# Two-layer hybrid SSD, linear and softmax attention with dense FFN and MoE

A Trainium2 kernel in Tile, and a series of changes to it. Each change is traced through the code, then its result is given.

The kernel runs two `mixers` layers over 272 tokens, the first followed by a dense FFN and the second by an eight-expert MoE. Projection weights arrive as thirteen `w_in` windows per layer, loaded by `wload` into the three slots of pool `wa`. In the projections and the dense FFN, TensorE multiplies with weights split into high and low F32R parts. VectorE and ScalarE evacuate PSUM and, with GPSIMD, run the scans, norms and activations. Inside a layer, the Python generators `gla`, `blocks`, `ssd`, the gates and the attention streams are interleaved round by round by `together`, which fixes the code order. Tile supplies the semaphores and hands out slots: tiles of one tag take their slots in code order, and a slot passes on only after its earlier tile has been read.

## The inputs

The reference program's inputs, by name, type and shape:

~~~text
x: float32 [1, 256, 1024]
meta_tokens: float32 [16, 1024]
rel_bias: float32 [32, 4]
norm_mix_w: float32 [2, 1024]
norm_ffn_w: float32 [2, 1024]
w_in: float32 [2, 1024, 2856]
ssd_conv_w: float32 [2, 5, 768]
ssd_conv_b: float32 [2, 768]
ssd_dt_bias: float32 [2, 2, 4]
ssd_a_log: float32 [2, 2, 4]
ssd_d: float32 [2, 4]
ssd_norm_w: float32 [2, 256]
gla_gate_w2: float32 [2, 2, 16, 128]
gla_gate_b: float32 [2, 2, 128]
gla_norm_w: float32 [2, 64]
swa_sink: float32 [2, 4]
gqa_q_norm_w: float32 [2, 64]
gqa_k_norm_w: float32 [2, 64]
w_out: float32 [2, 1024, 1024]
ffn_w_gate: float32 [1, 1024, 2816]
ffn_w_up: float32 [1, 1024, 2816]
ffn_w_down: float32 [1, 2816, 1024]
moe_router: float32 [1, 1024, 8]
moe_w_gate: float32 [1, 8, 1024, 3584]
moe_w_up: float32 [1, 8, 1024, 3584]
moe_w_down: float32 [1, 8, 3584, 1024]
final_norm_w: float32 [1024]
~~~

## The kernel

This version passes the check below. Parts that the changes do not touch are left out, as marked.

~~~python
from contextlib import ExitStack
import numpy as np
import concourse.bacc as bacc
import concourse.bass as bass
import concourse.tile as tile
from concourse import bass_utils, mybir
F32 = mybir.dt.float32
F32R = mybir.dt.float32r
I32 = mybir.dt.int32
U32 = mybir.dt.uint32
AF = mybir.ActivationFunctionType
ALU = mybir.AluOpType
AX = mybir.AxisListType
PSUM = bass.MemoryType.PSUM
L = 272
NM = 16
S = 256
D = 1024
DC = 8
IN_W = 2856
FFN = 2816
NE = 8
FE = 3584
C = 96
CA = 64
EPS = 1e-6
NEG = -1.0e30
TOK = ((16, 128), (144, 128), (0, 16))
CHUNKS = ((0, 16), (16, 64), (80, 64), (144, 64), (208, 64))
REL0 = 271
RELW = 543
PARW = 136
# ... lines 33 to 96 left out
def build(tc, A, out, off):
    nc = tc.nc
    ctx = ExitStack()
    V, SC, GP, PE = nc.vector, nc.scalar, nc.gpsimd, nc.tensor
    def mm(o, a, b, start=True, stop=True, skip=False):
        if skip:
            return PE.matmul(o, a, b, start=start, stop=stop, skip_group_check=True)
        return PE.matmul(o, a, b, start=start, stop=stop)
    ps = ctx.enter_context(tc.tile_pool(name='ps', bufs=1, space=PSUM))
    def bank(tag, name, bufs):
        return ps.tile([128, 512], F32, tag=tag, name=name, bufs=bufs)
# ... lines 108 to 110 left out
    cg = ctx.enter_context(tc.tile_pool(name='cg', bufs=1))
    lctx = ExitStack()
    hp = ctx.enter_context(tc.tile_pool(name='hp', bufs=1, side='right'))
    hT = hp.tile([128, DC, L], F32, name='hT', tag='hT')
    cp = lctx.enter_context(tc.tile_pool(name='cp', bufs=1, side='right'))
    wa = ctx.enter_context(tc.tile_pool(name='wa', bufs=3))
    dr = ctx.enter_context(tc.tile_pool(name='dr', bufs=1, space=bass.MemoryType.DRAM))
    def wload(pool, src, nk, width):
        t = pool.tile([128, 2048], F32, tag='w', name='w')[:, :nk * width].rearrange('p (k f) -> p k f', k=nk)
        nc.sync.dma_start(t, src.rearrange('(k p) f -> p k f', p=128))
        return t
    def split(hi, lo, src, eng=None):
        a = SC.copy(hi, src)
        return a, (eng or V).tensor_tensor(lo, src, hi.bitcast(F32), op=ALU.subtract)
    def wsplit(pool, w, bufs, size=2048, parts=1, cols=False):
        k, f = w.shape[1], w.shape[2]
        hl = [pool.tile([128, size], F32R, tag=t, name=t, bufs=bufs)[:, :k * f].rearrange('p (k f) -> p k f', k=k)
# ... lines 128 to 134 left out
    def mm3(o, a, b, start, stop):
        PE.matmul(o, a[0], b[0], start=start, stop=False)
        PE.matmul(o, a[0], b[1], start=False, stop=False)
        PE.matmul(o, a[1], b[0], start=False, stop=stop)
    ident = cg.tile([128, 128], F32, name='ident')
    cst = cp.tile([128, A['cst'].shape[1] - 128], F32, name='cst')
    def K(name):
        o, w = off[name]
        return cst[:, o - 128:o - 128 + w]
    bias = [cp.tile([128, 4, L], F32, name=f'bias{j}') for j in range(2)]
    bias4 = cp.tile([128, L], F32, name='bias4')
    par = cp.tile([128, PARW], F32, name='par')
# ... lines 147 to 151 left out
    w2p = cp.tile([64, 2, 2, 128], F32, name='w2p')
    selH = cp.tile([8, 4], F32R, name='selH')
    selP = cp.tile([8, 128], F32R, name='selP')
    ones = cg.tile([128, 128], F32, name='ones')
    nhalf = cg.tile([128, 24], F32, name='nhalf')
    az = [cp.tile([128, 2, 4, 128], F32, name=f'az{d}') for d in range(2)]
    azm = [cp.tile([16, 4, 16], F32, name=f'azm{d}') for d in range(2)]
    rsx = cg.tile([128, 3], F32, name='rsx')
    msx = cg.tile([128, 3], F32, name='msx')
    def col(i):
        return colsP[:, i:i + 1]
    def pow_rs(s_, o_, scale, eps):
        V.tensor_scalar(o_, s_, scale, eps, op0=ALU.mult, op1=ALU.add)
        return GP.tensor_tensor(o_, o_, nhalf[:o_.shape[0], :o_.shape[1]], op=ALU.pow)
    UNITS = ((1024, 136), (1800, 128), (1160, 128), (1288, 256), (256, 256), (512, 256), (768, 256), (0, 256),
             (1544, 256), (2344, 256), (2600, 256), (1832, 256), (2088, 256))
    def load_win(l, us):
        if l == 1 or len(us) > 3:
            us = [UNITS[i] for i in (0, 1, 2, 3, 9, 10, 4, 5, 6, 11, 12, 8, 7)][13 - len(us):]
        return {f0: wload(wa, A['w_in'][l, :, f0:f0 + w], DC, w) for f0, w in us}
    lnexp = 'natural_log_exp_and_others'
    tc.keep_in_program_order(SC.preload_act_table_set(lnexp))
    fctx = ExitStack()
    wx = fctx.enter_context(tc.tile_pool(name='wx', bufs=1, side='right', reuse_waits='tile'))
    sctx = ExitStack()
    st = sctx.enter_context(tc.tile_pool(name='st', bufs=1, side='right', reuse_waits='tile'))
    SP = nc.sync
    relb = st.tile([32, 4], F32, name='relb')
    oh = st.tile([32, RELW], F32, name='oh')
    fb = st.tile([4, RELW], F32, name='fb')
# ... lines 182 to 197 left out
    def pair_wx(n):
        return wx.tile([128, DC, L], F32R, name=n, tag=n)
# ... lines 200 to 202 left out
    for c in range(DC):
# ... lines 204 to 206 left out
        sq = st.tile([128, L], F32, name='sq0', bufs=4)
# ... lines 208 to 216 left out
    scr0 = dr.tile([4, RELW], F32, name='scr0')
    scr = dr.tile([128, 4 * RELW], F32, name='scr')
# ... lines 219 to 227 left out
    def late_setup(st):
        V.tensor_copy(selH, K('sel8')[:8])
        V.tensor_copy(selP, w2p[0:8, 0, 0, :])
        mskd = st.tile([128, 4 * L], F32, name='mskd', tag='P', bufs=3)[:, :3 * L]
        SP.dma_start(mskd, A['masks'])
        msk = mskd.rearrange('p (a k) -> p a k', a=3)
        for j, o in ((0, REL0 - 16), (1, REL0 - 144)):
            SP.dma_start(bias[j], bass.AP(tensor=scr.tensor, offset=scr.offset + o,
                                          ap=[[4 * RELW - 1, 128], [RELW, 4], [1, L]]))
        for h in range(4):
            SP.dma_start(bias4[32 * h:32 * h + 32],
                         bass.AP(tensor=scr.tensor, offset=scr.offset + h * RELW + REL0,
                                 ap=[[4 * RELW - 1, 32], [1, L]]))
        for j in range(2):
            V.tensor_tensor(bias[j], bias[j], msk[:, j:j + 1, :].to_broadcast([128, 4, L]), op=ALU.add)
        V.tensor_tensor(bias4, bias4, msk[:, 2, :], op=ALU.add)
    def bcast_rs(dst, rs_cols):
        for (o, n), r in zip(TOK, rs_cols):
            mm(dst[:, o:o + n], r.to_broadcast([n, 128]), ident[:n, :n])
    class Stats:
        def __init__(self, pool, eng):
            self.pool, self.eng = pool, eng
            self.acc = pool.tile([128, L], F32, name='sqa', tag='gq')
        def add(self, src, c):
            if c == 0:
                SC.activation(self.acc, src, AF.Square)
                return
            sq = self.pool.tile([128, L], F32, name='sq', tag='ca', bufs=2)
            SC.activation(sq, src, AF.Square)
            self.eng.tensor_tensor(self.acc, self.acc, sq, op=ALU.add)
        def rs(self, bk=mb_):
            b = bk('stat')
            V.memset(rsx, 1.0)
            with tc.manual_schedule(engines={mybir.EngineType.PE}):
                for i, (o, n) in enumerate(TOK):
                    mm(b[:n, i:i + 1], self.acc[:, o:o + n], ones[:, 0:1], start=(i == 0), skip=True)
            V.tensor_scalar(rsx[:, 0:2], b[:, 0:2], 1.0 / D, EPS, op0=ALU.mult, op1=ALU.add)
            V.tensor_scalar(rsx[:16, 2:3], b[:16, 2:3], 1.0 / D, EPS, op0=ALU.mult, op1=ALU.add)
            V.tensor_copy(msx, rsx)
            return GP.tensor_tensor(rsx, rsx, nhalf[:, :3], op=ALU.pow)
    def rs_rows(pool, bk=mb_):
        r = pool.tile([128, L], F32, name='rsBs', tag='rsBs')
# ... lines 270 to 273 left out
    def apply_norm(pool, tmp, r, w0):
        uT = [pool.tile([128, DC, L], F32R, name=n, tag=n) for n in ('uTh', 'uTl')]
        b = pp('rsB')
        bcast_rs(b, [r[:n, i:i + 1] for i, (o, n) in enumerate(TOK)])
        for c in range(DC):
            t = tmp.tile([128, L], F32, name='un', tag='ca', bufs=2)
# ... lines 280 to 282 left out
    def mixers(l, uT, un, wk, wx, q0, rooted=None):
        rsB = None
        mixT = []
        def put(c, ts, src):
            if not mixT:
                mixT.extend(pair(n, t) if l else wx.tile([128, DC, L], F32R, name=n, tag=t)
                            for n, t in (('mixh', 'uTh'), ('mixl', 'uTl')))
            split(mixT[0][:, c, ts], mixT[1][:, c, ts], src)
        NQ = L - q0
        QT = TOK if q0 == 0 else TOK[:2]
        meta = q0 == 0
        def wcols(f0, fw):
            for a, w in UNITS:
                if a <= f0 and f0 + fw <= a + w:
                    return un[a], f0 - a
            raise ValueError(f0)
        wcnt = [0]
        tg = {'b': bm, 'p': pp, 'm': mb_}
        def gpv(where, i):
            return GP if str(i) in where else V
        def wpair():
            wcnt[0] += 1
            if l == 1 and wcnt[0] % 3 == 1:
                w = wf.tile([128, 2048], F32R, tag='w', name='wx')
            elif l == 0 and wcnt[0] % 4 > 1:
                w = up.tile([128, DC * L], F32R, name='wx', tag=('uTh', 'uTl')[wcnt[0] % 2])
            else:
                w = wo.tile([128, 2048], F32R, tag='w', name='wx')
            return [t.rearrange('p (k f) -> p k f', k=DC) for t in (w[:, 0:1024], w[:, 1024:2048])]
        def proj_mm(hl, name, t0):
            b = pp(name)
            for c in range(DC):
# ... lines 315 to 328 left out
        def evac(dst, b):
            if rsB is None:
                SC.copy(dst, b[:, :L])
            else:
                V.tensor_tensor(dst, b[:, :L], rsB, op=ALU.mult)
        def projv(f0, nblk, dst, bk):
            for i in range(nblk):
                b = proj(f0 + 128 * i, 'v', eng=gpv(('012', '2')[l], (f0 + 128 * i) // 128 % 10))
                t = wk.tile([128, L + 4], F32, name='vT', tag='xp', bufs=2)[:, :L]
                SC.copy(t, b[:, :L])
                b = bk('vtok')
                for jj, (t0, n) in enumerate(TOK):
                    PE.transpose(b[:n, 128 * jj:128 * jj + 128], t[:, t0:t0 + n], ident)
                if rsB is None:
                    cpy = SC.copy if 'v' in ('xvdcp', 'dxv')[l] else V.tensor_copy
                    cpy(dst[:, 0:2, 128 * i:128 * i + 128], b[:, :256].rearrange('p (j f) -> p j f', j=2))
                    cpy(dst[:16, 2, 128 * i:128 * i + 128], b[:16, 256:384])
                else:
                    for jj, (t0, n) in enumerate(TOK):
                        if 'v' in ('xvdcp', 'dxv')[l]:
                            SC.activation(dst[:n, jj, 128 * i:128 * i + 128], b[:n, 128 * jj:128 * jj + 128], AF.Copy,
                                          scale=rsx[:n, jj:jj + 1])
                            continue
                        V.tensor_scalar(dst[:n, jj, 128 * i:128 * i + 128], b[:n, 128 * jj:128 * jj + 128],
                                        rsx[:n, jj:jj + 1], None, op0=ALU.mult)
        def col_rs(r, b, scale):
            V.memset(r, 1.0)
            for i, (o, n) in enumerate(QT):
                V.tensor_scalar(r[:n, i:i + 1], b[:n, i:i + 1], scale, EPS, op0=ALU.mult, op1=ALU.add)
            GP.tensor_tensor(r, r, nhalf[:, :3], op=ALU.pow)
# ... lines 359 to 365 left out
        dx, dn = (wk.tile([128, L], F32, name=n, tag=n)[:8] for n in ('dx', 'dn'))
        du = wk.tile([8, L], F32, name='du', tag='e', bufs=2)
        dl = wk.tile([8, L], F32, name='dl', tag='e', bufs=2)
        s3 = wk.tile([8, 3, L], F32, name='s3')
        xg, gn = (wk.tile([128, 2 * L], F32, name=n, tag=n).rearrange('p (d t) -> p d t', d=2) for n in ('xg', 'gn'))
# ... lines 371 to 378 left out
        ga = wk.tile([64, L], F32, name='ga', tag='ca', bufs=2)
# ... lines 380 to 400 left out
        gq, gk = (wk.tile([128, L], F32, name=n, tag=n) for n in ('gq', 'gk'))
        gv = wk.tile([128, 768], F32, name='gv', tag='gv').rearrange('p (j f) -> p j f', j=3)
# ... lines 403 to 408 left out
        gb = wk.tile([128, 2, L], F32, name='gb')
        V.tensor_tensor_scan(gb[:, 0, :], K('mf'), xg[:, 0, :], 0.0, op0=ALU.mult, op1=ALU.add)
        V.tensor_tensor_scan(gb[:, 1, ::-1], K('mb')[:, ::-1], xg[:, 1, ::-1], 0.0, op0=ALU.mult, op1=ALU.add)
        eb, en = (wk.tile([128, 2 * L], F32, name=n, tag=n).rearrange('p (d t) -> p d t', d=2) for n in ('eb', 'en'))
# ... lines 413 to 426 left out
        s3s = [wk.tile([8, 2, L], F32R, name=n) for n in ('s3h', 's3l')]
# ... lines 428 to 439 left out
        def silu(*a, **kw):
            with tc.issue_after(last[0].ins):
                last[0] = SC.activation(*a, AF.Silu, **kw)
        xc = wk.tile([128, 6, L], F32, name='xc')
        zT = wk.tile([128, 2, L], F32, name='zT')
        rT = wk.tile([128, 2, L], F32, name='rT')
        qk = wk.tile([128, 3, L], F32, name='qk')
        av = wk.tile([128, 3, 128], F32, name='av')
        sq_ = wk.tile([128, 3, L], F32, name='sqk')
        sv = wk.tile([128, 3, 128], F32, name='sv')
        def conv(i):
            b = proj(256 + 128 * i, 'xbc', eng=gpv(('', '3')[l], i))
            xp = wk.tile([128, L + 4], F32, name='xpad', tag='xp', bufs=2)
            V.memset(xp[:, 0:2], 0.0)
            V.memset(xp[:, L + 2:L + 4], 0.0)
            evac(xp[:, 2:L + 2], b)
            ca = wk.tile([128, L], F32, name='ca', tag='ca', bufs=2)
            w0 = 24 + l * 30 + i
            if 'c' in ('xvdcp', 'dxv')[l]:
                SC.activation(ca, xp[:, 0:L], AF.Copy, scale=col(w0))
            else:
                V.tensor_scalar(ca, xp[:, 0:L], col(w0), None, op0=ALU.mult)
            for k in range(1, 5):
                V.scalar_tensor_tensor(ca, xp[:, k:k + L], col(w0 + 6 * k), ca, op0=ALU.mult, op1=ALU.add)
            silu(xc[:, i, :], ca, bias=col(84 + 6 * l + i))
        def blocks():
            projv(1288, 2, gv, bm)
            yield
            yield from rest_a()
            for i in range(6):
                conv(i)
                if i == 1:
                    steps()
                yield
        def gate(f0, dst, name):
            for i in range(2):
                b = proj(f0 + 128 * i, name, t0=q0, eng=gpv(('01', '1')[l], i))
                d = dst[:, i, q0:]
                if rsB is not None:
                    x = wk.tile([128, L + 4], F32, name='gx', tag='xp', bufs=2)[:, :NQ]
                    V.scalar_tensor_tensor(x, b[:, :NQ], 0.5, rsB[:, q0:], op0=ALU.mult, op1=ALU.mult)
                else:
                    x = wk.tile([128, L + 4], F32, name='gx', tag='xp', bufs=2)[:, :NQ]
                    SC.activation(x, b[:, :NQ], AF.Copy, scale=0.5)
                exp(d, x, func=AF.Tanh)
                V.scalar_tensor_tensor(d, d, 1.0, x, op0=ALU.add, op1=ALU.mult)
                yield
        def rest_a():
            for a in range(3):
                b = proj(2344 + 128 * a, 'aq', eng=gpv(('', '0')[l], a))
                SC.copy(qk[:, a, :], b[:, :L])
                yield
            projv(2728, 1, av, bm)
            yield
        def rest_s():
            for a in range(3):
                b = proj(1832 + 128 * a, 'sq')
                if a == 2:
                    evac(sq_[:, a, :], b)
                elif l == 0:
                    V.scalar_tensor_tensor(sq_[:, a, :], b[:, :L], 0.125, rsB, op0=ALU.mult, op1=ALU.mult)
                else:
                    SC.activation(sq_[:, a, :], b[:, :L], AF.Copy, scale=0.125)
                yield
            projv(2216, 1, sv, bm)
            yield
        def exp(o, i, func=AF.Exp, **kw):
            last[1:] = last[1:] or [last[0]]
            with tc.issue_after(last[1].ins):
                return SC.activation(o, i, func, **kw)
        def ssd():
            xk = wk.tile([128, 3, 256], F32, name='xk', tag='xk')
# ... lines 512 to 516 left out
            tk = wk.tile([128, 3, 3, 8], F32, name='tk')
# ... lines 518 to 525 left out
            w8 = wx.tile([128, 4 * L], F32, name='w8', tag='A2')[:, :1024].rearrange('p (a t) -> p a t', a=8)
# ... lines 527 to 531 left out
            Bm = wk.tile([128, 2, 2, 32], F32, name='Bm')
# ... lines 533 to 535 left out
            t4 = wk.tile([128, 6, 4], F32, name='t4')
            m4 = wk.tile([128, 6], F32, name='m4')
# ... lines 538 to 542 left out
            x4 = wk.tile([128, 2 * L], F32, name='x4', tag='xg')[:, :256].rearrange('p (h c) -> p h c', h=4)
# ... lines 544 to 547 left out
            cbs = wx.tile([128, 2, 2, L], F32, name='cbs', tag='A1')
# ... lines 549 to 558 left out
            e4 = wk.tile([128, L], F32, name='e4', tag='gq')
# ... lines 560 to 564 left out
            if meta:
# ... lines 566 to 570 left out
                w4 = wk.tile([128, 2, 16], F32, name='w4')
# ... lines 572 to 584 left out
            if meta:
# ... lines 586 to 591 left out
                em = wk.tile([128, 2, 4, 16], F32, name='em')
# ... lines 593 to 602 left out
            for h in range(4):
# ... lines 604 to 608 left out
                pab = wk.tile([128, 2, 256], F32, name='pab', tag='pab', bufs=2)
                SC.copy(pab, b.rearrange('p (d t) -> p d t', d=2))
                for j in range(2):
# ... lines 612 to 614 left out
                    e = wk.tile([128, L], F32, name='e', tag='e', bufs=2)
                    d1 = wk.tile([128, 128], F32, name='d1', tag='d1', bufs=2)
# ... lines 617 to 655 left out
            ry = wk.tile([128, 3], F32, name='ry')
# ... lines 657 to 666 left out
        def head_stats(srcs, nh, scales, name, bk, raw=False):
            w = 2 * len(srcs)
            b = bk(name)
            for a, s_ in enumerate(srcs):
                sq = wk.tile([128, L], F32, name='sqm', tag='ca', bufs=2)
# ... lines 672 to 674 left out
            r = wk.tile([128, 3, len(srcs), 2], F32, name=name, tag=name)
            toks, eps_ = QT if nh else TOK, {}
            for P_, j0, j1 in ((128, 0, 2), (16, 2, len(toks))):
                if j0 == j1:
                    continue
                for a0, a1, sc_, ep in scales:
                    for i0, i1 in ([(i, i + 1) for i in range(j0, j1)] if raw else [(j0, j1)]):
                        e_ = ep
                        if raw:
                            if i0 == 0:
                                me = wk.tile([128, 3], F32, name='epx', tag='epx', bufs=4)
# ... lines 686 to 694 left out
        def head_bcast(b, r, a, toks):
            for j, (o, n) in enumerate(toks):
                for e in range(2):
                    mm(b[64 * e:64 * e + 64, o:o + n], r[:n, j, a, e:e + 1].to_broadcast([n, 64]), ident[:n, :n])
        def gla():
# ... lines 700 to 705 left out
            kt = wk.tile([128, 2, 3, 128], F32, name='kt', tag='xk')
# ... lines 707 to 715 left out
            qbd = [wx.tile([128, 4, L], F32, name=f'qbd{d}', tag=f'A{d + 1}') for d in range(2)]
# ... lines 717 to 735 left out
            def stc(d, c):
                par = 0 if c == 0 else (c - 1) % 2
                o = (d * 4 + c - d) * 64
                return stp[par][:, o:o + 64]
            sst = wk.tile([128, 640], F32, name='sst', tag='sst').rearrange('p (d c v) -> p d c v', d=2, c=5)
# ... lines 741 to 753 left out
            for j in range(2):
# ... lines 755 to 760 left out
                a = wk.tile([128, 4, 128], F32, name='azs', tag='pab', bufs=2)
# ... lines 762 to 803 left out
        def gla_end():
# ... lines 805 to 808 left out
            for g in range(2):
                b = rob('roB')
                head_bcast(b, ro, g, QT)
                V.scalar_tensor_tensor(os_[:, g, q0:], os_[:, g, q0:], col(104 + l), b[:, q0:L],
                                       op0=ALU.mult, op1=ALU.mult)
                V.tensor_tensor(os_[:, g, q0:], os_[:, g, q0:], rT[:, g, q0:], op=ALU.mult)
                put(2 + g, slice(q0, L), os_[:, g, q0:])
                yield
        pts = [0]
        def pt_tile():
            pts[0] += 1
            n = pts[0] % (4, 6)[l]
            if n < (2, 4)[l]:
                t = wk.tile([128, 512], F32, name='PT', tag='PT', bufs=(2, 4)[l])
            else:
                t = wk.tile([128, 2 * L], F32, name='PT', tag=('eb', 'en')[n % 2])[:, :512]
            return t.rearrange('p (h t) -> p h t', h=4)
        def attend(j, bk, q2, kf, v, v4, swa, ch):
            def qkh(h, qs):
                p0 = 64 * (h % 2)
                return q2[p0:p0 + 64, h // 2, qs], kf[(h % 2) ^ (h // 2)][p0:p0 + 64, :]
            b = bk('at')
            if j < 2:
                t0 = TOK[j][0]
                P = wk.tile([128, 4 * L], F32, name='P', tag='P', bufs=3).rearrange('p (h t) -> p h t', h=4)
                nm = wk.tile([128, 4], F32, name='nm', tag='nm', bufs=3)
                den = wk.tile([128, 4], F32, name='den', tag='den', bufs=3)
# ... lines 836 to 857 left out
                Pm = wk.tile([128, 4, 32], F32, name='Pm', tag='Pm', bufs=1)
                GP.tensor_copy(Pm, P[:, :, 0:32])
                yield
                PT = [pt_tile() for _ in range(2)]
                PTm = wk.tile([128, 128], F32, name='PTm', tag='PTm', bufs=2)
# ... lines 863 to 877 left out
                ot = wk.tile([128, 768], F32, name='ot', tag='gv')[:, :256]
# ... lines 879 to 886 left out
            P = wk.tile([128, L], F32, name='P4', tag='P4', bufs=1)
            nm, den = (wk.tile([128, 1], F32, name=n, tag=n, bufs=2) for n in ('nm4', 'den4'))
# ... lines 889 to 912 left out
            PT = pt_tile()
# ... lines 914 to 925 left out
        def rep4(v, name, tag, size):
            b = bm(name)
            mm(b[:, :128], K('r4z')[:16], v[:16, 2, :])
            v4 = wk.tile([128, size], F32, name=name, tag=tag)[:, :256].rearrange('p (h c) -> p h c', h=4)
# ... lines 930 to 934 left out
        def swapped(k, name, tag):
            b = bm(name)
            mm(b[:, :L], K('swap'), k)
            ks = wk.tile([128, L], F32, name=name, tag=tag)
            V.tensor_copy(ks, b[:, :L])
            return ks
        def gqa():
# ... lines 942 to 945 left out
            for i in range(2):
                rw = wk.tile([128, 128], F32, name=f'rw{i}')
# ... lines 948 to 950 left out
            for a in range(3):
# ... lines 952 to 954 left out
                t2 = wk.tile([128, L], F32, name='t2', tag='ca', bufs=2)
# ... lines 956 to 963 left out
            at['g'] = (qk[:, 0:2, :], (qk[:, 2, :], ks), av, av4, False, 6)
        def swa():
            sv4 = rep4(sv, 'sv4', 'sst', 640)
            ks = swapped(sq_[:, 2, :], 'sks', 'dn')
            yield
            at['s'] = (sq_[:, 0:2, :], (sq_[:, 2, :], ks), sv, sv4, True, 4)
        at = {}
        def late(n, g, *a):
            for _ in range(n):
                yield
            yield from g(*a)
        def stream(j, k, bk):
            while k not in at:
                yield
            yield from attend(j, bk, *at[k])
        def together(*gs):
            live = list(gs)
            while live:
                for g in list(live):
                    try:
                        next(g)
                    except StopIteration:
                        live.remove(g)
        def gla_gate():
            yield from gate(1544, rT, 'gr')
            yield from gla_end()
        def ssd_gate():
            yield from gate(0, zT, 'z')
            yield
        together(gla(), blocks(), late(6, gqa))
        if l == 0:
            late_setup(wk)
        ss = [(int(a[1]), a[0], tg[a[2]]) for a in 'g0b g1b s0b s1p g2b s2b'.split() if meta or a[1] < '2']
        together(ssd(), rest_s(), late(3, gla_gate), late(5, ssd_gate), late(4, swa),
                 *[late((0, 1, 7, 9, 10, 11)[i], stream, *a) for i, a in enumerate(ss)])
        return mixT
    tg = {'m': mb_, 'b': bm, 'p': pp}
    def w_out(l, mixT, q0, done):
        ready = []
        for i, c0 in enumerate((2, 6, 4, 0)):
            w = wload(wa, A['w_out'][l, 128 * c0:128 * c0 + 256], 2, D)
            for n in range(2):
                t = (wf if l == 1 and (2 * i + n) % 3 == 2 else wo).tile([128, 2048], F32R, tag='w', name='wx')
                hl = [t_.rearrange('p (k f) -> p k f', k=2) for t_ in (t[:, 0:1024], t[:, 1024:2048])]
                sp_ = split(hl[0], hl[1], w[:, :, 512 * n:512 * n + 512])
                for mi in range(4):
                    m = 4 * n + mi
                    o = tg[('pppppppp', ('mpbmpbmp', 'mpmpmpmp')[l])[i == 3][m]]('wo')[:, :L - q0]
                    for p_ in range(2):
                        for k in range(2):
                            a = hl[p_][:, k, 128 * mi:128 * mi + 128]
                            PE.matmul(o, a, mixT[0][:, c0 + k, q0:], start=(p_ == k == 0), stop=(p_ == k == 1))
                            if p_ == 0:
                                PE.matmul(o, a, mixT[1][:, c0 + k, q0:], start=False, stop=False)
                    V.tensor_tensor(hT[:, m, q0:], hT[:, m, q0:], o, op=ALU.add)
                    if i == 3:
                        if ready:
                            done(*ready.pop())
                        ready.append((hT[:, m, :], m))
        with tc.high_priority(100) if l == 1 else ExitStack():
            done(*ready.pop())
        return sp_
    up = ctx.enter_context(tc.tile_pool(name='up', bufs=1, reuse_waits='tile'))
    wo = ctx.enter_context(tc.tile_pool(name='wo', bufs=2, reuse_waits='tile'))
    def pair(name, tag):
        return up.tile([128, DC * L], F32R, name=name, tag=tag).rearrange('p (c t) -> p c t', c=DC)
    def raw_split(u, h, m, w0):
        SC.activation(u[0][:, m, :], h, AF.Copy, scale=col(w0 + m))
        return V.scalar_tensor_tensor(u[1][:, m, :], h, col(w0 + m), u[0][:, m, :].bitcast(F32), op0=ALU.mult, op1=ALU.subtract)
    with tc.tile_pool(name='wk0', bufs=1, reuse_waits='tile') as wk:
        mixT = mixers(0, uT, win, wk, wx, 0)
    wf = ctx.enter_context(tc.tile_pool(name='wf', bufs=1, reuse_waits='tile'))
    mp = ctx.enter_context(tc.tile_pool(name='mp', bufs=1, reuse_waits='tile'))
    sj = mp.tile([128, 4], F32, name='sj')
    rj = mp.tile([128, 2], F32, name='rj')
    rt = mp.tile([128, DC, NE], F32, name='rt')
    fwc = mp.tile([128, DC], F32, name='fwc')
    cm = mp.tile([128, 392], F32, name='cm')
    iotaC, gt, all1, iota8 = cm[:, 0:128], cm[:, 128:256], cm[:, 256:384], cm[:, 384:392]
    with tc.tile_pool(name='fw', bufs=1, reuse_waits='tile') as fw, \
            tc.tile_pool(name='wb', bufs=2, reuse_waits='tile') as wb:
        stt = Stats(fw, V)
        uT = [pair(n, n) for n in ('uTh', 'uTl')]
        def stat_split(h, m):
            lo = raw_split(uT, h, m, 16)
            if m < 8 - 3:
                stt.add(h, m)
            elif m < 7:
                left.append((h, m))
            else:
                for a in left + [(h, m)]:
# ... lines 1055 to 1057 left out
        w_out(0, mixT, 0, stat_split)
        stt.rs(pp)
        fctx.close()
        fp = fctx.enter_context(tc.tile_pool(name='fp', bufs=1, reuse_waits='tile'))
        fcnt, rsB = [0], None
        def fload(*a):
            fcnt[0] += 1
            return wload({'a': wa, 'b': wb}['aaabb'[(fcnt[0] - 1) % 5]], *a)
        scnt = [0]
        def fsplit(w):
            scnt[0] += 1
            k, f = w.shape[1], w.shape[2]
            if scnt[0] % 3 != 2:
                hl = [fw.tile([128, 2048], F32R, tag='fw', name='fw', bufs=4)[:, :k * f].rearrange('p (k f) -> p k f', k=k)
# ... lines 1072 to 1076 left out
            for i in range(2):
                t = wo.tile([128, 2048], F32R, tag='w', name='wx')
# ... lines 1079 to 1083 left out
        ff = [fp.tile([128, 22, L], F32R, name=n) for n in ('ffh', 'ffl')]
        for f0 in range(0, FFN, 256):
# ... lines 1086 to 1088 left out
            for i in range(2):
# ... lines 1090 to 1096 left out
                sg = fp.tile([128, L], F32, name='sg', tag='sg', bufs=2)
# ... lines 1098 to 1107 left out
        for m2 in range(4):
# ... lines 1109 to 1115 left out
            for mi in range(2):
                m = 2 * m2 + mi
                t = fp.tile([128, L], F32, name='sg', tag='sg', bufs=2)
# ... lines 1119 to 1126 left out
    sp = ctx.enter_context(tc.tile_pool(name='sp', bufs=1, reuse_waits='tile'))
    with tc.tile_pool(name='wk1', bufs=1, reuse_waits='tile') as wk:
        mixT = mixers(1, uT, win, wk, wk, 16, rooted)
    def stat_logit(h, m):
# ... lines 1131 to 1143 left out
        if c == 3:
            for j in range(2):
                jk = ep.tile([128, 512], F32, name='jk', tag='jk', bufs=2)
# ... lines 1147 to 1152 left out
    wb = ctx.enter_context(tc.tile_pool(name='wb2', bufs=4, side='right', reuse_waits='tile'))
    mq = ctx.enter_context(tc.tile_pool(name='mq', bufs=1, reuse_waits='tile'))
    ep = ctx.enter_context(tc.tile_pool(name='ep', bufs=1, reuse_waits='tile'))
    hq = ctx.enter_context(tc.tile_pool(name='hq', bufs=1, reuse_waits='tile'))
    hr = hq.tile([128, 2, D], F32, name='hr')
    w_out(1, mixT, 16, stat_logit)
    def rstd_rows(r, ss):
        V.tensor_scalar(r, ss, 1.0 / D, EPS, op0=ALU.mult, op1=ALU.add)
        GP.tensor_tensor(r, r, nhalf[:, :2], op=ALU.pow)
    gat = mq.tile([128, 2, NE], F32, name='gat')
    rk = mq.tile([128, 2, NE], F32, name='rk')
    mxi = mq.tile([128, 1], I32, name='mxi')
    lg = mq.tile([128, 2, NE], F32, name='lg')
    v8 = mq.tile([128, 2, 8], F32, name='v8')
    i8 = mq.tile([128, 2, 8], U32, name='i8')
    f8 = mq.tile([128, 2, 8], F32, name='f8')
    ohs = mq.tile([128, 2, 2, NE], F32, name='ohs')
    sel = mq.tile([128, 2, NE], F32, name='sel')
    gg = mq.tile([128, 2, 2], F32, name='gg')
    mx = mq.tile([128, 1], F32, name='mx')
    rx = mq.tile([128, 2], F32, name='rx')
# ... lines 1174 to 1193 left out
    cnti = mq.tile([128, NE], I32, name='cnti')
    V.tensor_copy(cnti, b2[:, :NE])
    cnt, wdma = [0], []
    wc = ctx.enter_context(tc.tile_pool(name='wc', bufs=6, reuse_waits='tile'))
# ... lines 1198 to 1200 left out
    def eslot(k, src, nk):
        if k in 'uU':
            t = up.tile([128, DC * L], F32, name='w', tag='uTl' if k == 'u' else 'uTh')
        elif k == 'h':
            t = hp.tile([128, DC * L], F32, name='w', tag='hT')
        else:
            t = slots[k].tile([128, 2048], F32, name='w', tag='w')
        t = t[:, :2048].rearrange('p (k f) -> p k f', k=nk)
        wdma.append(nc.sync.dma_start(t, src.rearrange('p (k f) -> p k f', k=nk)))
        return t
    def eload(src, nk):
        if early:
            return early.pop(0)
        cnt[0] += 1
        return eslot(order[(cnt[0] - 1) % len(order)], src, nk)
    def gu_units(w, fb):
        return [(w[fb, u], 4) for u in range(4)]
    def dn_units(w, fb):
        return [(w[fb, u], 2) for u in (4, 5)]
# ... lines 1220 to 1228 left out
    acc = hp.tile([128, DC * L], F32, name='acc', tag='hT')[:, :2 * D].rearrange('p (j f) -> p j f', j=2)
    def more(n, body):
        if n is None:
            return body()
        with tc.If(n > CA):
            body()
    def select(rcol, gcol, rj):
        Gr = ep.tile([128, 2, C], F32, name='Gr')
        for j in range(2):
            V.tensor_scalar(Gr[:, j], iotaC[:, :C], rcol[j], rj[:, j:j + 1], op0=ALU.is_equal, op1=ALU.mult)
        G2 = ep.tile([128, 2, 2, CA], F32, name='G2')
        G4 = ep.tile([128, 2, 4, 32], F32, name='G4')
        for j in range(2):
            for t, a, n in ((G2, 0, 2), (G4, CA, 4)):
                V.tensor_scalar(t[:, j], iotaC[:, None, a:a + 128 // n].to_broadcast([128, n, 128 // n]), rcol[j], gcol[j],
                                op0=ALU.is_equal, op1=ALU.mult)
        return G2.rearrange('p j a c -> p j (a c)'), G4.rearrange('p j a c -> p j (a c)'), Gr
    def turn(G2, G4, _):
        b = pp('gT')
        for i, G in enumerate((G2, G4)):
            for j in range(2):
                PE.transpose(b[:, 256 * i + 128 * j:256 * i + 128 * j + 128], G[:, j], ident)
        b = b.rearrange('p (i t) -> p i t', i=2)
        gc = ep.tile([128, 2], F32, name='gc', tag='gc', bufs=2)
        V.tensor_reduce(gc, b, axis=AX.X, op=ALU.add)
        GT = ep.tile([128, 2, 256], F32R, name='GT', tag='GT', bufs=2)
        V.tensor_scalar(GT, b, 0.0, None, op0=ALU.is_gt)
        return GT[:, 0], GT[:, 1], gc
    def pick(xe, Gr, k4, bk=pp, after=None):
        b = bk('xe')
        with tc.issue_after(after.ins) if after else ExitStack(), tc.manual_schedule(engines={mybir.EngineType.PE}):
            for kk in range(4):
                k = 4 * k4 + kk
                for j in range(2):
                    last = mm(b[:, C * kk:C * kk + C], hr[:, j, 128 * k:128 * k + 128], Gr[:, j],
                              start=(j == 0), stop=(j == 1))
        V.tensor_tensor(xe[:, 4 * k4:4 * k4 + 4, :], b[:, :4 * C].rearrange('p (k c) -> p k c', k=4),
                        fwc[:, 4 * k4:4 * k4 + 4, None].to_broadcast([128, 4, C]), op=ALU.mult)
        return last
    def new_xe():
        return ep.tile([128, DC, C], F32, name='xe', tag='xe', bufs=2)
    def gate_up(xe, w_, fb, n, between=None):
        b, b4 = mb_('gu'), mb_('gx')
        V.memset(b4[:, :256], 0.0)
        units = gu_units(w_, fb)
        for p_ in range(2):
            ws = [eload(*u) for u in units[2 * p_:2 * p_ + 2]]
            for k in range(DC):
                for s_ in range(2):
                    mm(b[64 * s_:64 * s_ + 64, 256 * p_:256 * p_ + 256], xe[:, k, 0:CA], ws[k // 4][:, k % 4, 256 * s_:256 * s_ + 256],
                       start=(p_ == 0 and k == 0), stop=(k == DC - 1), skip=True)
            def rest():
                for k in range(DC):
                    for q in range(4):
                        mm(b4[32 * q:32 * q + 32, 128 * p_:128 * p_ + 128], xe[:, k, CA:C], ws[k // 4][:, k % 4, 128 * q:128 * q + 128],
                           start=False, stop=(k == DC - 1), skip=True)
            more(n, rest)
            if p_ == 0 and between:
                between()
        return b, b4
    def act(b, b4):
        sg = ep.tile([128, 256], F32, name='esg', tag='esg', bufs=2)
        s4 = ep.tile([128, 128], F32, name='es4', tag='es4', bufs=2)
# ... lines 1292 to 1295 left out
    def turn_sg(sg, s4):
# ... lines 1297 to 1300 left out
        eh = ep.tile([128, 384], F32, name='eh', tag='eh', bufs=2)
        SC.copy(eh, b[:, :384])
        return eh
    def down(dn, eh, w_, fb, n):
        ws = [eload(*u) for u in dn_units(w_, fb)]
        for c in range(4):
# ... lines 1307 to 1310 left out
        if fb == 0:
            for d in dn[1:]:
                V.memset(d, 0.0)
        def rest():
            for i in range(2):
                for c in range(4):
                    mm(dn[1 + i][32 * c:32 * c + 32, :], eh[:, 256 + 32 * c:288 + 32 * c],
                       ws[c // 2][:, c % 2, 512 * i:512 * i + 512], start=False, stop=(fb == nb - 1), skip=True)
        more(n, rest)
    def gated(dn, gc):
        oe = ep.tile([128, 2, 512], F32R, name='oe')
        t = wf.tile([128, 2048], F32R, tag='w', name='oe4')
# ... lines 1323 to 1331 left out
    def scatter(oe, oe4, GT, GT4, n, to, fro):
        for i in range(2):
            for j in range(2):
                b = pp('sct')
                mm(b, GT[:, 128 * j:128 * j + 128], oe[:, i])
                def rest():
                    for p_ in range(2):
                        mm(b, GT4[:, 128 * j:128 * j + 128], oe4[p_][:, i], start=False, stop=(p_ == 1), skip=True)
                more(n, rest)
                V.tensor_tensor(to[:, j, 512 * i:512 * i + 512], fro[:, j, 512 * i:512 * i + 512], b, op=ALU.add)
    sel_of = lambda e: select([rk[:, j, e:e + 1] for j in range(2)], [gat[:, j, e:e + 1] for j in range(2)], rx)
    banks = lambda: [bm('dn') for _ in range(3)]
    S_, T_, X_, dn, oes, sgs, nr = {}, {}, {0: new_xe()}, {}, {}, {}, {}
    Gr0 = ep.tile([128, 2, C], F32, name='Gr0', tag='Gr')
    for j in range(2):
        last = V.tensor_scalar(Gr0[:, j], iotaC[:, :C], rk[:, j, 0:1], rx[:, j:j + 1], op0=ALU.is_equal, op1=ALU.mult)
    pick(X_[0], Gr0, 1, mb_, pick(X_[0], Gr0, 0, mb_))
    with tc.issue_after(last.ins):
        V.tensor_tensor(gg[:, :, 1:2], v8[:, :, 1:2], v8[:, :, 0:1], op=ALU.subtract)
# ... lines 1351 to 1355 left out
        for j in range(2):
            V.tensor_scalar(gat[:, j], ohs[:, j, 0], gg[:, j, 0:1], None, op0=ALU.mult)
            V.scalar_tensor_tensor(gat[:, j], ohs[:, j, 1], gg[:, j, 1:2], gat[:, j], op0=ALU.mult, op1=ALU.add)
        S_[0] = sel_of(0)
    def finish(i, eh):
        e, fb = steps[i]
        if fb == 0:
            dn[e] = banks()
        down(dn[e], eh, wm[e], fb, nr[e])
        if fb == nb - 1 and e < NE - 1:
            oes[e] = gated(dn.pop(e), T_[e][2])
    with tc.manual_schedule(engines={mybir.EngineType.PE}):
        for i, (e, fb) in enumerate(steps):
# ... lines 1369 to 1371 left out
            def between():
                if i > 0:
                    ehs.append(turn_sg(*sgs.pop(i - 1)))
                if fb == 0:
                    T_[e] = turn(*S_[e])
                if fb == 2 and e > 0:
                    scatter(*oes.pop(e - 1), *T_.pop(e - 1)[:2], nr[e - 1], acc, hr if e == 1 else acc)
                if fb == 3 and e + 1 < NE:
                    S_[e + 1] = sel_of(e + 1)
                    X_[e + 1] = new_xe()
                if fb in (4, 5) and e + 1 < NE:
                    pick(X_[e + 1], S_[e + 1][2], fb - 4)
            bgu = gate_up(X_[e], wm[e], fb, nr[e], between)
            if ehs:
                finish(i - 1, ehs[0])
            with tc.high_priority(200) if i == len(steps) - 1 else ExitStack():
                sgs[i] = act(*bgu)
    def final(fin, res):
        for n in range(2):
            fs = slice(512 * n, 512 * n + 512)
            for j in range(2):
                h = acc[:, j, fs]
                jk = ep.tile([128, 512], F32, name='jk', tag='jk', bufs=2)
                SC.activation(jk, h, AF.Square, accum_out=sj[:, 2 * j + n:2 * j + n + 1])
                (GP if j in [1] else V).tensor_tensor(res[:, j, fs], h, fin[:, fs], op=ALU.mult)
        V.tensor_tensor(rj, sj[:, 0::2], sj[:, 1::2], op=ALU.add)
        rstd_rows(rj, rj)
        for j in range(2):
            for n in range(2):
                fs = slice(512 * n, 512 * n + 512)
                if (j, n) == (0, 1):
                    SC.activation(res[:, j, fs], res[:, j, fs], AF.Copy, scale=rj[:, j:j + 1])
                else:
                    V.tensor_scalar(res[:, j, fs], res[:, j, fs], rj[:, j:j + 1], None, op0=ALU.mult)
            nc.sync.dma_start(out[0, 128 * j:128 * j + 128, :], res[:, j])
    with tc.high_priority(200):
        eh = turn_sg(*sgs.pop(i))
    fin = ep.tile([128, D], F32, name='fin', tag='fin')
    finish(i, eh)
    with tc.issue_after(wdma[-1].ins):
        SP.dma_start(fin, A['final_norm_w'][None, :].to_broadcast([128, D]))
    scatter(*gated(dn[NE - 1], T_[NE - 1][2]), *T_[NE - 1][:2], nr[NE - 1], acc, acc)
    res = up.tile([128, DC * L], F32, name='res', tag='uTl')[:, :2 * D].rearrange('p (j f) -> p j f', j=2)
    final(fin, res)
    most = nc.values_load(mxi[0:1, 0:1], min_val=0, max_val=S)
    with tc.If(most > C):
        rk2 = ep.tile([128, 2, NE], F32, name='rk2')
        V.tensor_copy(rk2, rk)
        order = 'abab'
        for _ in range((S - 1) // C):
            V.tensor_scalar(rk2, rk2, -float(C), None, op0=ALU.add)
            with tc.For_i(0, NE, 1) as e:
                rc = ep.tile([128, 2, 2], F32, name='rc')
                V.tensor_copy(rc[:, 0, :], rk2[:, :, bass.ds(e, 1)].rearrange('p j o -> p (j o)'))
                V.tensor_copy(rc[:, 1, :], gat[:, :, bass.ds(e, 1)].rearrange('p j o -> p (j o)'))
                w = wm[bass.ds(e, 1)].rearrange('o b u p f -> (o b) u p f')
                sl = select([rc[:, 0, j:j + 1] for j in range(2)], [rc[:, 1, j:j + 1] for j in range(2)], rx)
                GT, GT4, gc = turn(*sl)
                xe = new_xe()
                for k4 in range(2):
                    pick(xe, sl[2], k4)
                do = banks()
                for fb in range(nb):
                    down(do, turn_sg(*act(*gate_up(xe, w, fb, None))), w, fb, None)
                scatter(*gated(do, gc), GT, GT4, None, acc, acc)
        fin = ep.tile([128, D], F32, name='fin', tag='fin')
        GP.dma_start(fin, A['final_norm_w'][None, :].to_broadcast([128, D]))
        final(fin, res)
    ctx.close()
_INS = ['rel_bias', 'w_in', 'w_out', 'ffn_w_gate', 'ffn_w_up', 'ffn_w_down', 'moe_router', 'final_norm_w']
def _laid(g):
    h = np.concatenate([g('meta_tokens'), g('x')[0]], axis=0)
    rows = [g('norm_mix_w').reshape(16, 128), g('norm_ffn_w')[0].reshape(8, 128), g('ssd_conv_w').reshape(60, 128),
            g('ssd_conv_b').reshape(12, 128), g('ssd_norm_w').reshape(4, 128), g('gla_gate_b').reshape(4, 128),
            np.tile(g('gla_norm_w'), (1, 2)), np.tile(g('gqa_q_norm_w'), (1, 2)), np.tile(g('gqa_k_norm_w'), (1, 2)),
# ... lines 1447 to 1464 left out
def kernel(**inputs):
# ... lines 1466 to 1470 left out
    A = {n: nc.dram_tensor(f"in_{n}", a.shape, mybir.dt.from_np(a.dtype), kind="ExternalInput").ap()
         for n, a in arrays.items()}
    out = nc.dram_tensor("out", (1, S, D), F32, kind="ExternalOutput").ap()
# ... lines 1474 to 1478 left out
~~~

## The check

Each version is built for the chip and then run in the instruction-level simulator with its race detector on. The run must end, and the outputs must be finite and agree with the reference within bounds. A version can fail by a data race (a PSUM bank conflict among them), a semaphore race, a deadlock, NaN or inf, wrong values, a read of memory that it has not written, or a refusal by the build. The simulator fills memory that was never written with NaN and refuses most reads of bytes that still belong to an earlier tile. Tile gives a tile its slot at its first write; tiles of one tag take their slots in the order in which the code first writes them, while other ready work may be reordered; a deadlock over slots is found when the kernel is built.

## Change 1, to the kernel above

~~~diff
--- before.py
+++ after.py
@@ -167,7 +167,7 @@
              (1544, 256), (2344, 256), (2600, 256), (1832, 256), (2088, 256))
     def load_win(l, us):
         if l == 1 or len(us) > 3:
-            us = [UNITS[i] for i in (0, 1, 2, 3, 9, 10, 4, 5, 6, 11, 12, 8, 7)][13 - len(us):]
+            us = [UNITS[i] for i in ([0, 1, 2, 3, 4, 5, 6, 7, 8, 9, 10, 11, 12], [0, 1, 2, 3, 4, 5, 6, 7, 9, 8, 10, 11, 12])[l]][13 - len(us):]
         return {f0: wload(wa, A['w_in'][l, :, f0:f0 + w], DC, w) for f0, w in us}
     lnexp = 'natural_log_exp_and_others'
     tc.keep_in_program_order(SC.preload_act_table_set(lnexp))
~~~

The change replaces the single order in which `load_win` issues its `w_in` window loads with one list per layer, so the `rest_a` windows now come after the `conv` windows and, in layer 0, after both gate windows. Two things are to be checked: whether the three `wa` slots can be freed and refilled in the order in which `mixers` reads the windows, and whether the `[13 - len(us):]` suffix still names exactly the windows not yet loaded.

`wa` has `bufs=3`, and every `wload` tile carries `tag='w'`, so loads take slots in list order. From index 3 on, layer 0's list names the windows at 1288, 256, 512, 768, 0, 1544, 2344, 2600. `blocks` reads 1288 in `projv(1288, 2, gv, bm)`, then calls `rest_a`, and only then `conv`. With 1288 read, the windows 256, 512 and 768 fill the three slots and the load of 0 waits.

`conv` reads those three. A window is read when its columns are split into the two halves of one tile from `wpair`; `proj_mm` multiplies from that pair, `hl`. In layer 0 `wpair` steps through tag `w` of `wo` and the tags `uTh` and `uTl` of `up` by `wcnt[0] % 4`. The four pairs of `rest_a` come before those of `conv` in the code and step through these same tags, so the pairs of `conv` cannot be written first. `rest_a` needs 2344, queued behind 0 and 1544. The slots wait for `conv`, `conv` for `rest_a`, and `rest_a` for a slot.

Each list is a permutation of 0 to 12 that starts 0, 1, 2, so ten units select indices 3 to 12. The suffix is sound, and the circle over `wa` stops the build.

Verdict: it deadlocks.

Result: the version deadlocked.

~~~text
DeadlockException: Deadlock detected!
Tile w_6376 (needed by I-6377, InstDMACopy from kernel.py::1209) is waiting for a slot of tag 'hT' of pool 'hp' (bufs=1); all of that tag's slots are held by hT_64.
Tile w_124 (needed by I-125, InstDMACopy from kernel.py::120) is waiting for a slot of tag 'w' (without tag= or offset=, a tile's tag is its name) of pool 'wa' (bufs=3); all of that tag's slots are held by w_118, w_120, w_122.
If the tiles on a line above must be live at the same time, raise bufs= for their tag or give some of them another tag.
  line 1474, in kernel: with tile.TileContext(nc, schedule_with_timeline_sim=True) as tc:
~~~

## Change 2, to the kernel above

~~~diff
--- before.py
+++ after.py
@@ -167,7 +167,7 @@
              (1544, 256), (2344, 256), (2600, 256), (1832, 256), (2088, 256))
     def load_win(l, us):
         if l == 1 or len(us) > 3:
-            us = [UNITS[i] for i in (0, 1, 2, 3, 9, 10, 4, 5, 6, 11, 12, 8, 7)][13 - len(us):]
+            us = [UNITS[i] for i in ([0, 1, 2, 3, 4, 5, 6, 7, 8, 9, 10, 11, 12], [0, 1, 2, 3, 4, 5, 6, 7, 9, 8, 10, 11, 12])[l]][13 - len(us):]
         return {f0: wload(wa, A['w_in'][l, :, f0:f0 + w], DC, w) for f0, w in us}
     lnexp = 'natural_log_exp_and_others'
     tc.keep_in_program_order(SC.preload_act_table_set(lnexp))
@@ -465,7 +465,6 @@
         def blocks():
             projv(1288, 2, gv, bm)
             yield
-            yield from rest_a()
             for i in range(6):
                 conv(i)
                 if i == 1:
@@ -817,9 +816,11 @@
         pts = [0]
         def pt_tile():
             pts[0] += 1
-            n = pts[0] % (4, 6)[l]
-            if n < (2, 4)[l]:
+            n = pts[0] % 6
+            if n < 2 or l == 1 and n < 4:
                 t = wk.tile([128, 512], F32, name='PT', tag='PT', bufs=(2, 4)[l])
+            elif n < 4:
+                t = up.tile([128, DC * L], F32, name='PT', tag=('uTh', 'uTl')[n % 2])[:, :512]
             else:
                 t = wk.tile([128, 2 * L], F32, name='PT', tag=('eb', 'en')[n % 2])[:, :512]
             return t.rearrange('p (h t) -> p h t', h=4)
@@ -990,36 +991,51 @@
         def ssd_gate():
             yield from gate(0, zT, 'z')
             yield
-        together(gla(), blocks(), late(6, gqa))
+        def rest():
+            yield from rest_a()
+            yield from rest_s()
+        together(gla(), blocks())
         if l == 0:
             late_setup(wk)
-        ss = [(int(a[1]), a[0], tg[a[2]]) for a in 'g0b g1b s0b s1p g2b s2b'.split() if meta or a[1] < '2']
-        together(ssd(), rest_s(), late(3, gla_gate), late(5, ssd_gate), late(4, swa),
-                 *[late((0, 1, 7, 9, 10, 11)[i], stream, *a) for i, a in enumerate(ss)])
+        ss = [(int(a[1]), a[0], tg[a[2]]) for a in ('g0b s0b g1b s1p g2p s2p', 'g0p g1b s0p s1b')[l].split() if meta or a[1] < '2']
+        together(late((0, 1)[l], ssd), rest(), late(6, gla_gate), late((4, 6)[l], ssd_gate),
+                 late(4, gqa), late(12, swa),
+                 *[late((12, 8)[l] + (3, 1)[l] * i, stream, *a) for i, a in enumerate(ss)])
         return mixT
     tg = {'m': mb_, 'b': bm, 'p': pp}
-    def w_out(l, mixT, q0, done):
+    def w_out(l, wk, mixT, q0, done):
         ready = []
-        for i, c0 in enumerate((2, 6, 4, 0)):
-            w = wload(wa, A['w_out'][l, 128 * c0:128 * c0 + 256], 2, D)
+        banks = ('mmmmmmmmpbmpbmpb', 'ppppppppmmmmmmmm')[l]
+        for kh in range(2):
             for n in range(2):
-                t = (wf if l == 1 and (2 * i + n) % 3 == 2 else wo).tile([128, 2048], F32R, tag='w', name='wx')
-                hl = [t_.rearrange('p (k f) -> p k f', k=2) for t_ in (t[:, 0:1024], t[:, 1024:2048])]
-                sp_ = split(hl[0], hl[1], w[:, :, 512 * n:512 * n + 512])
-                for mi in range(4):
-                    m = 4 * n + mi
-                    o = tg[('pppppppp', ('mpbmpbmp', 'mpmpmpmp')[l])[i == 3][m]]('wo')[:, :L - q0]
-                    for p_ in range(2):
-                        for k in range(2):
-                            a = hl[p_][:, k, 128 * mi:128 * mi + 128]
-                            PE.matmul(o, a, mixT[0][:, c0 + k, q0:], start=(p_ == k == 0), stop=(p_ == k == 1))
-                            if p_ == 0:
-                                PE.matmul(o, a, mixT[1][:, c0 + k, q0:], start=False, stop=False)
-                    V.tensor_tensor(hT[:, m, q0:], hT[:, m, q0:], o, op=ALU.add)
-                    if i == 3:
-                        if ready:
-                            done(*ready.pop())
-                        ready.append((hT[:, m, :], m))
+                w = wload(wa, A['w_out'][l, 512 * kh:512 * kh + 512, 512 * n:512 * n + 512], 4, 512)
+                for m2 in range(2):
+                    src = w[:, :, 256 * m2:256 * m2 + 256]
+                    if l == 1:
+                        t = (wf if (4 * kh + 2 * n + m2) % 3 == 2 else wo).tile([128, 2048], F32R, tag='w', name='wx')
+                        hl = [t[:, 0:1024], t[:, 1024:2048]]
+                    elif (4 * kh + 2 * n + m2) % 3 == 1:
+                        hl = [wk.tile([128, 4 * L], F32R, tag=t, name='wx') for t in ('A1', 'A2')]
+                    else:
+                        t = wo.tile([128, 2048], F32R, tag='w', name='wx')
+                        hl = [t[:, 0:1024], t[:, 1024:2048]]
+                    hl = [t[:, :1024].rearrange('p (k f) -> p k f', k=4) for t in hl]
+                    sp_ = split(hl[0], hl[1], src)
+                    m = 4 * n + 2 * m2
+                    for mi in range(2):
+                        o = tg[banks[m + mi + 8 * kh]]('wo')[:, :L - q0]
+                        for p_ in range(2):
+                            for k in range(4):
+                                a = hl[p_][:, k, 128 * mi:128 * mi + 128]
+                                PE.matmul(o, a, mixT[0][:, 4 * kh + k, q0:], start=(p_ == k == 0), stop=(p_ == 1 and k == 3))
+                                if p_ == 0:
+                                    PE.matmul(o, a, mixT[1][:, 4 * kh + k, q0:], start=False, stop=False)
+                        V.tensor_tensor(hT[:, m + mi, q0:], hT[:, m + mi, q0:], o, op=ALU.add)
+                    if kh == 1:
+                        for mi in range(2):
+                            if ready:
+                                done(*ready.pop())
+                            ready.append((hT[:, m + mi, :], m + mi))
         with tc.high_priority(100) if l == 1 else ExitStack():
             done(*ready.pop())
         return sp_
@@ -1055,7 +1071,7 @@
                     with tc.issue_after(lo.ins):
                         stt.add(*a)
         left = []
-        w_out(0, mixT, 0, stat_split)
+        w_out(0, wx, mixT, 0, stat_split)
         stt.rs(pp)
         fctx.close()
         fp = fctx.enter_context(tc.tile_pool(name='fp', bufs=1, reuse_waits='tile'))
@@ -1155,7 +1171,7 @@
     ep = ctx.enter_context(tc.tile_pool(name='ep', bufs=1, reuse_waits='tile'))
     hq = ctx.enter_context(tc.tile_pool(name='hq', bufs=1, reuse_waits='tile'))
     hr = hq.tile([128, 2, D], F32, name='hr')
-    w_out(1, mixT, 16, stat_logit)
+    w_out(1, None, mixT, 16, stat_logit)
     def rstd_rows(r, ss):
         V.tensor_scalar(r, ss, 1.0 / D, EPS, op0=ALU.mult, op1=ALU.add)
         GP.tensor_tensor(r, r, nhalf[:, :2], op=ALU.pow)
~~~

The change reorders the window loads, moves `rest_a` behind `blocks`, reschedules the attention streams, gives layer 0's `pt_tile` the `up` slots, and recuts `w_out` into 512-row halves. Two things are to be checked: whether the three `wa` slots turn over in the order `rest` and the gates read them, and whether `PT` and `wpair` tiles sharing `uTh` and `uTl` release without a cyclic wait.

Layer 0 loads 1288, 256, 512, 768, 0, 1544, 2344, 2600, 1832, 2088 through three `wa` slots. `blocks` reads the first four in that order. In the second `together`, 0 and 1544 hold two slots. `rest` reads 2344 in rounds 1 and 2, 2600 in 3 and 4, 1832 in 5 and 6, 2088 in 7 and 8, so the third slot can serve all four in turn. `ssd_gate` reads 0 in rounds 5 and 6, `gla_gate` 1544 in 7 and 8. Layer 1 loads 2344 before 1544 and enters both gates in round 7. No read ever has more than two earlier windows unread, so the slots turn over.

In layer 0, `pt_tile` takes `uTh` at `n` equal to 2 and `uTl` at 3, tags that `wpair` also uses. Streams start in round 13 or later, after the projections of `rest` and both gates have ended in round 8. On both tags the split tiles come first and wait for no `PT`; a `PT` waits only for tiles earlier in its tag. No circle joins the two.

Verdict: it passes the check.

Result: the version passed the check.

## Change 3, on top of change 2

~~~diff
--- before.py
+++ after.py
@@ -465,6 +465,7 @@
         def blocks():
             projv(1288, 2, gv, bm)
             yield
+            yield from rest_a()
             for i in range(6):
                 conv(i)
                 if i == 1:
~~~

The change puts `yield from rest_a()` back into `blocks` ahead of the `conv` loop, while `rest` still calls `rest_a` later. Two things are to be checked: whether the second pass of `rest_a` leaves `qk` and `av` with the values `gqa` and `attend` need, and whether the windows at 2344 and 2600 can get `wa` slots before `conv` has read the windows loaded ahead of them.

`qk` and `av` are created once per call of `mixers`, and both passes write the same elements from the same columns, 2344 to 2855. `rest` makes its pass in rounds 1 to 4 of the second `together`, and `late(4, gqa)` enters `gqa` in round 5. The values would be right.

Layer 0 loads 1288, 256, 512, 768, 0, 1544, 2344, 2600 in that order through the three `wa` slots. After `projv(1288, 2, gv, bm)` has read 1288, the slots hold 256, 512 and 768, and the load of 0 waits. `conv` reads those three by splitting their columns into pairs from `wpair`, but on the tags of `wo` and `up` its pairs follow the four pairs of `rest_a`. `rest_a` needs 2344, queued behind 0 and 1544. Slots wait for `conv`, `conv` for `rest_a`, `rest_a` for a slot.

A second circle lies behind it: 0 and 1544, unread until the gates, and 2344, kept for `rest`, would fill the slots when the first pass asks for 2600. The build stops sooner, at the load of 0.

Verdict: it deadlocks.

Result: the version deadlocked.

~~~text
DeadlockException: Deadlock detected!
Tile w_6563 (needed by I-6564, InstDMACopy from kernel.py::1226) is waiting for a slot of tag 'hT' of pool 'hp' (bufs=1); all of that tag's slots are held by hT_64.
Tile w_124 (needed by I-125, InstDMACopy from kernel.py::120) is waiting for a slot of tag 'w' (without tag= or offset=, a tile's tag is its name) of pool 'wa' (bufs=3); all of that tag's slots are held by w_118, w_120, w_122.
If the tiles on a line above must be live at the same time, raise bufs= for their tag or give some of them another tag.
  line 1491, in kernel: with tile.TileContext(nc, schedule_with_timeline_sim=True) as tc:
~~~
